# A change to a kernel

A Trainium2 kernel in raw Bass. Each change is traced through the code before it is run; then its result is given, and at the end why.

## The inputs

From the reference program:

~~~python
D_MODEL = 1024
BATCH = 1
SEQ = 256
DEPTH = 2
CHUNK = 64
Q_BLOCK = 128
EPS = 1e-6
NEG_INF = -1e30
GM_WIDTH = 512
GM_GROUPS = 4
GM_CH = GM_WIDTH // GM_GROUPS
GM_SPAN = 128
MLA_HEADS = 4
MLA_Q_RANK = 256
MLA_KV_RANK = 128
MLA_NOPE = 128
MLA_ROPE = 64
MLA_V = 128
ROPE_THETA = 10000.0
DIFF_HEADS = 4
DIFF_HEAD = 64
DIFF_V = 2 * DIFF_HEAD
REL_BUCKETS = 32
REL_MAX_DIST = 128
N_BRANCH = 3
BRANCH_WIDTH = 512
FFN_DENSE = 2816
N_EXPERTS = 8
TOP_K = 2
FFN_EXPERT = 3584
N_DENSE = (DEPTH + 1) // 2
N_MOE = DEPTH // 2
A_COLS = 2 * GM_WIDTH
C_Q_COLS = DIFF_HEADS * 2 * DIFF_HEAD
C_K_COLS = DIFF_HEADS * 2 * DIFF_HEAD
C_V_COLS = DIFF_HEADS * DIFF_V
IN_SIZES = (A_COLS, MLA_Q_RANK, MLA_KV_RANK, MLA_ROPE, C_Q_COLS, C_K_COLS, C_V_COLS)
IN_SPLITS = tuple(int(v) for v in np.cumsum(IN_SIZES)[:-1])
IN_WIDTH = int(sum(IN_SIZES))
kernel_name = 'hybrid_gmlp_mla_diffattn_moe_encoder'
~~~

The reference program's inputs, by name, type and shape:

~~~text
x: float32 [1, 256, 1024]
g_mix: float32 [2, 1024]
w_in: float32 [2, 1024, 3008]
gm_ln_g: float32 [2, 512]
gm_ln_b: float32 [2, 512]
gm_w_s: float32 [2, 4, 128, 128]
gm_b_s: float32 [2, 4, 128]
mla_g_cq: float32 [2, 256]
mla_g_ckv: float32 [2, 128]
mla_w_uq: float32 [2, 256, 768]
mla_w_ukv: float32 [2, 128, 1024]
diff_lq1: float32 [2, 64]
diff_lk1: float32 [2, 64]
diff_lq2: float32 [2, 64]
diff_lk2: float32 [2, 64]
diff_g_sub: float32 [2, 128]
rel_bias: float32 [32, 4]
w_gate: float32 [2, 3, 1024, 1024]
b_gate: float32 [2, 3, 1024]
w_branch: float32 [2, 3, 512, 1024]
w_o: float32 [2, 1024, 1024]
g_ffn: float32 [2, 1024]
ffn_w1: float32 [1, 1024, 2816]
ffn_w3: float32 [1, 1024, 2816]
ffn_w2: float32 [1, 2816, 1024]
moe_router: float32 [1, 1024, 8]
moe_w1: float32 [1, 8, 1024, 3584]
moe_w3: float32 [1, 8, 1024, 3584]
moe_w2: float32 [1, 8, 3584, 1024]
g_final: float32 [1024]
~~~

## The kernel

This version passes the check below. Parts that the changes do not touch are left out, as marked.

~~~python
import math
from contextlib import ExitStack
import concourse.bass as bass
from concourse import mybir
F32 = mybir.dt.float32
F32R = mybir.dt.float32r
I32 = mybir.dt.int32
ALU = mybir.AluOpType
ACT = mybir.ActivationFunctionType
AX = mybir.AxisListType
P = 128
TOKENS, D, DEPTH = 256, 1024, 2
NB = TOKENS // P
KD = D // P
# ... lines 15 to 20 left out
HD = 64
# ... lines 22 to 28 left out
SLOT = P
EXTRA = 2 * TOKENS // (SLOT + 1)
SLOTS = NE + EXTRA
# ... lines 32 to 63 left out
R_FFN = R_MIX + DEPTH * KD
R_CQ = R_FFN + DEPTH * KD
# ... lines 66 to 69 left out
G_ROUTE = R_FFN + KD
# ... lines 71 to 85 left out
G_O = 18
# ... lines 87 to 115 left out
    bank = USES[at][1]
# ... lines 117 to 119 left out
def encoder(nc, ins, out):
    ctx = ExitStack()
    with ctx:
        arena_bytes = 212480
        base = -(-nc.sbuf_base // 512) * 512
        ctx.enter_context(nc.sbuf_tensor("arena", [P, arena_bytes // 4], F32))
# ... lines 126 to 139 left out
        X = keep("X", [P, NB, D])
# ... lines 141 to 143 left out
        hhi = keep("hhi", [P, KD, TOKENS], F32R)
        hlo = keep("hlo", [P, KD, TOKENS], F32R)
        hT = at("hT", over_h, [P, KD, TOKENS])
# ... lines 147 to 160 left out
        nrs = keep("nrs", [P, 5, NB])
        nrq = keep("nrq", [P, NB])
        st = keep("st", [P, 18, 8])
        rt = keep("rt", [P, KD, NE])
# ... lines 165 to 242 left out
        hehi = w("hehi", o, [P, KD, SLOT], F32R)
        helo = w("helo", o + 4096, [P, KD, SLOT], F32R)
        Gm = w("Gm", o + 8192, [P, NB, SLOT])
# ... lines 246 to 266 left out
        qS = keep("qS", [P, NB, SLOTS + 1])
# ... lines 268 to 293 left out
        big = [ctx.enter_context(nc.psum_tensor(f"big{i}", [P, 2, 512], F32)) for i in range(2)]
        small = ctx.enter_context(nc.psum_tensor("small", [P, 4, 512], F32))
        def sem(name):
            return ctx.enter_context(nc.semaphore(name))
# ... lines 298 to 315 left out
        unit_done = sem("unit_done")
# ... lines 317 to 322 left out
        x_ready = sem("x_ready")
# ... lines 324 to 330 left out
        norm_hi = sem("norm_hi")
# ... lines 332 to 383 left out
        first_gather = sem("first_gather")
# ... lines 385 to 391 left out
        g_ready = sem("g_ready")
# ... lines 393 to 425 left out
        def mixer_unit(l, u):
# ... lines 427 to 432 left out
            elif g in G_GATES:
                n, half = divmod(G_GATES.index(g), 2)
                src = w_gate[l, n, 512 * j:512 * j + 512, 512 * half:512 * half + 512]
            elif g in G_BRS:
# ... lines 437 to 468 left out
        def turn_tiles(t):
            p, half = divmod(t, 2)
            part = slice(4 * half, 4 * half + 4)
            hi, lo = hidden_tiles(p)
            return hi[:, part, :], lo[:, part, :]
# ... lines 474 to 483 left out
        def _(sp):
            for b in range(NB):
                sp.dma_start(X[:, b, :], ins["x"][0, b * P:(b + 1) * P, :]).then_inc(x_in[b], 16)
            for u in range(NU):
# ... lines 488 to 493 left out
                if u >= RAW:
                    sp.wait_ge(unit_done, u - RAW + 1)
# ... lines 496 to 510 left out
            def load_expert(s, e, first=False):
                for n in range(UNITS):
                    if not first or n >= RING:
                        sp.wait_ge(eunit_done, UNITS * s + (n - RING + 1))
                    elif n == 0:
                        sp.wait_ge(merged_ready, 4 * DEPTH)
                    elif n == E_GATES:
                        sp.wait_ge(freed[3], nth_use((DEPTH - 1, "MT3"))[1])
                    elif n == E_GATES + E_MERGED:
                        sp.wait_ge(unit_done, NU)
# ... lines 521 to 530 left out
            for b in range(NB):
                sp.wait_ge(x_ready, 12 + 2 * b + 2)
# ... lines 533 to 535 left out
        def _(pool):
            pool.dma_start(rb[:, :], ins["rel_bias"]).then_inc(rel_in, 16)
            pool.dma_start(onehot[:, :], ins["onehot"]).then_inc(rel_in, 16)
            def gate_bias(l):
                bank, n = nth_use((l, "WS"))
                for i in range(6):
                    if i == 0:
                        pool.wait_ge(filled[bank], n)
                    elif i < 3:
                        pool.wait_ge(v_ready, l + 1)
                    else:
                        pool.wait_ge(gate_sum, 6 * l + i - 2)
                    part = slice(512 * (i % 2), 512 * (i % 2) + 512)
                    row = ins["b_gate"][l, i // 2:i // 2 + 1, part].to_broadcast([P, 512])
                    pool.dma_start(gbias[i % 3][:, :], row).then_inc(gbias_in[i % 3], 16)
            def middle_weights(l):
                row = ins["gm_ln_g"][l:l + 1, :].to_broadcast([P, GM])
                pool.dma_start(lng[:, :], row).then_inc(mix_in, 16)
                row = ins["gm_ln_b"][l:l + 1, :].to_broadcast([P, GM])
                pool.dma_start(lnb[:, :], row).then_inc(mix_in, 16)
                pool.dma_start(wuq[:, :, :], ins["mla_w_uq"][l].rearrange("(k p) n -> p k n", p=P)).then_inc(mix_in, 16)
                pool.dma_start(wukv[:, :], ins["mla_w_ukv"][l]).then_inc(mix_in, 16)
                pool.dma_start(wsr[:, :, :], ins["gm_w_s"][l].rearrange("g p q -> p g q")).then_inc(mix_in, 16)
            pool.wait_ge(raw_in[1], 16)
            for i, name in enumerate(("diff_lq1", "diff_lk1", "diff_lq2", "diff_lk2")):
# ... lines 561 to 567 stand in the diff
            line = bass.AP(bias_line, 0, [[0, P], [1, skew_row]])
            pool.dma_start(skew[:, :], line).then_inc(bias_out, 16)
            pool.wait_ge(bias_out, 16)
            width = 2 * TOKENS - 1
# ... lines 572 to 577 stand in the diff
            pool.wait_ge(zero_ready, 1)
            for s in range(SLOTS + 1):
                pool.wait_ge(unit_done, MIX_UNITS + 6 + 3 * s // 2)
                pool.dma_start(xs_all[SLOT * s:SLOT * s + SLOT, :], zeros[:, :]).then_inc(zeroed, 16)
            for s in range(NE - 1, SLOTS):
                pool.wait_ge(unit_done, MIX_UNITS + 6 + 3 * (s + SLOTS + 2 - NE) // 2)
                done = y_out if s == NE - 1 else zeroed
                pool.dma_start(y_all[SLOT * s:SLOT * s + SLOT, :], zeros[:, :]).then_inc(done, 16)
            pool.wait_ge(x_ready, 8)
            middle_weights(1)
            gate_bias(1)
            pool.wait_ge(freed[3], nth_use((DEPTH - 1, "MT3"))[1])
            row = ins["g_final"].rearrange("(a d) -> a d", a=1).to_broadcast([P, D])
            pool.dma_start(gfin[:, :], row).then_inc(fin_in, 16)
            for b in range(NB):
                pool.wait_ge(xn_ready[b], 1)
            pool.wait_ge(rows_ready, 1)
            for c in range(2):
                for b in range(NB):
                    pool.indirect_dma_start(xs_all[:, :], bass.IndirectOffsetOnAxis(ap=rowi[:, c, b:b + 1], axis=0),
                                            xn[:, b, :], None).then_inc(scattered, 16)
            pool.wait_ge(scattered, 16 * 2 * NB)
            def slot_in(s):
                pool.dma_start(xs, xs_all[bass.ds(SLOT * s, SLOT), :]).then_inc(xs_in, 16)
# ... lines 602 to 605 left out
            with pool.Fori(1, last + 1) as s:
                pool.wait_ge(marked, 2 * s - 1)
                pool.wait_ge(he_ready, 2 * s)
                pool.tensor_tensor(mark[:, :], eps[:, :], eps[:, :], ALU.add).then_inc(marked, 1)
                slot_in(s + 1)
                pool.wait_ge(marked, 2 * s)
                pool.wait_ge(y_ready, s)
                pool.tensor_tensor(mark[:, :], eps[:, :], eps[:, :], ALU.add).then_inc(marked, 1)
                pool.dma_start(y_all[bass.ds(SLOT * (s - 1), SLOT), :], ysb[:, :]).then_inc(y_out, 16)
            pool.wait_ge(marked, 2 * last + 1)
            pool.wait_ge(y_out, 16 * (last + 1))
            pool.tensor_tensor(mark[:, :], eps[:, :], eps[:, :], ALU.add).then_inc(marked, 1)
            for i in range(2 * NB):
                c, b = divmod(i, NB)
                if i:
                    pool.wait_ge(early_added, i)
                pool.indirect_dma_start(ysb[:, :], None, y_all[:, :],
                                        bass.IndirectOffsetOnAxis(ap=rowi[:, c, b:b + 1], axis=0)).then_inc(early_in, 16)
                pool.wait_ge(early_in, 16 * (i + 1))
                pool.tensor_scalar(ysb[:, :], ysb[:, :], chosen[:, 2 + c, b:b + 1], None, ALU.mult).then_inc(early_scaled, 1)
                pool.wait_ge(early_scaled, i + 1)
                pool.tensor_tensor(X[:, b, :], X[:, b, :], ysb[:, :], ALU.add).then_inc(early_added, 1)
        LQK_LOADS = 4
        MIX_LOADS = 5
# ... lines 630 to 636 stand in the diff
        def first_place(k):
            t = (small[:, 3, :], small[:, 2, :], small[:, 1, :], big[1][:, 0, :])[k // 2]
            return t[:, SLOT * (k % 2):SLOT * (k % 2) + SLOT]
        def gather_place(i, k):
            return big[i][:, 1, SLOT * k:SLOT * k + SLOT]
        def flat2(ap):
            return ap.rearrange("p a n -> p (a n)")
        @block.scalar
        def _(act):
            split = [0]
            def split_to(n):
                while split[0] <= min(n, NU - 1):
                    u = split[0]
                    _, kt, cols = units[u]
                    act.wait_ge(raw_in[u % RAW], 16 * (u // RAW + 1))
                    if u >= HI:
                        act.wait_ge(unit_done, u - HI + 1)
                    act.activation(whi[u % HI][:, 0:kt, 0:cols], raw[u % RAW][:, 0:kt, 0:cols],
                                   ACT.Copy).then_inc(hi_ready, 1)
                    split[0] += 1
            def turned_hi(n, gain, half):
                for k in range(4 * half, 4 * half + 4):
                    act.wait_ge(norm_turned, 4 * n + k // 2 + 1)
                    act.activation(hhi[:, k, :], norm_place(n, k), ACT.Copy,
                                   scale=pcol[:, gain + k:gain + k + 1]).then_inc(norm_hi, 1)
            def squares_of(n):
                for half in range(2):
                    for b in range(NB if n else 1):
                        if n:
                            act.wait_ge(x_ready, 4 * n - 4 + 2 * half + b + 1)
                        part = slice(512 * half, 512 * half + 512)
                        i = act.activation(xn[:, b, part], X[:, b, part], ACT.Square,
# ... lines 669 to 702 left out
            def gate(l, i):
                n, half = divmod(i, 2)
                part = gates[n][:, :, 512 * half:512 * half + 512]
                act.wait_ge(gate_sum, 6 * l + i + 1)
                act.activation(part, part, ACT.Tanh, scale=0.5).then_inc(gate_done[G_GATES[i] % 2], 1)
            def mixer(l):
                u0 = l * LAYER0_UNITS
                norm(2 * l, R_MIX + KD * l, u0)
                split_to(u0 + 4)
                act.wait_ge(unit_done, group_end(l, G_DQ))
                act.activation(flat2(qdT[:, :, :]), flat2(big[0][:, :, :]), ACT.Copy).then_inc(qd_ready, 1)
                split_to(u0 + 8)
                act.wait_ge(unit_done, group_end(l, G_C))
                act.wait_ge(rs_ready, 2 * l + 1)
                for b in range(NB):
                    i = act.activation(csb[:, b, :], big[0][:, b, 0:CW], ACT.Copy, scale=nrs[:, 2 * l, b:b + 1])
# ... lines 719 to 726 left out
                act.wait_ge(unit_done, group_end(l, G_V))
                for b in range(NB):
                    i = act.activation(vsb[:, b, :], big[0][:, b, :], ACT.Gelu_apprx_tanh, scale=nrs[:, 2 * l, b:b + 1],
# ... lines 730 to 732 left out
                act.wait_ge(unit_done, group_end(l, G_U))
                for b in range(NB):
                    i = act.activation(usb[:, b, :], big[1][:, b, :], ACT.Gelu_apprx_tanh, scale=nrs[:, 2 * l, b:b + 1])
# ... lines 736 to 852 left out
            def slot(s, first=False):
                for n in range(UNITS):
                    if first and n == EHI - 1:
                        act.wait_ge(logits_done, 1)
                    if first and n == EARLY:
                        act.wait_ge(unit_done, NU)
                    if first and n == 5:
                        act.wait_ge(lmax_ready, 1)
                        for b in range(NB):
                            i = act.activation(ex[:, b, :], lg[:, b, :], ACT.Exp, bias=lmax[:, b:b + 1],
                                               scale=nrs[:, 3, b:b + 1])
# ... lines 864 to 869 left out
                    for p in range(PAIRS):
                        if n == unit_end(p, 0) + 4:
# ... lines 872 to 874 left out
                            act.activation(hid[:, 0:pair_width(p)], flat2(big[0][0:SLOT, :, :])[:, 0:pair_width(p)],
# ... lines 876 to 888 left out
            act.wait_ge(unit_done, NU - 3)
            unit_hi(0, 0)
            act.activation(warm[:, 3:4], eps[:, :], ACT.Sqrt)
            def squares(b):
                for half in range(2):
                    act.wait_ge(x_ready, 8 + 2 * b + half + 1)
                    part = slice(512 * half, 512 * half + 512)
                    i = act.activation(xn[:, b, part], X[:, b, part], ACT.Square, accum_out=nss[:, 3, half, b:b + 1])
# ... lines 897 to 908 left out
            act.wait_ge(unit_done, NU - 2)
            unit_hi(0, 1)
            act.wait_ge(rs_ready, 4)
            for b in range(NB):
                act.activation(xn[:, b, :], X[:, b, :], ACT.Copy, scale=nrs[:, 3, b:b + 1]).then_inc(xn_ready[b], 1)
            for k in range(KD):
                act.wait_ge(first_gather, k // 2 + 1)
                a = act.activation(hehi[:, k, :], first_place(k), ACT.Copy, scale=pcol[:, G_ROUTE + k:G_ROUTE + k + 1])
# ... lines 917 to 930 left out
            for i in range(4):
                b, half = divmod(i, 2)
                act.wait_ge(spread_added, i + 1)
                part = slice(512 * half, 512 * half + 512)
                a = act.activation(xn[:, b, part], X[:, b, part], ACT.Square, accum_out=nss[:, 4, half, b:b + 1])
                if half:
                    a.then_inc(ss_ready, 1)
                if i >= 2:
                    last_scale(i - 2)
            for b in range(NB):
                act.wait_ge(x_ready, 12 + 2 * b + 1)
                act.dma_start(out[0, b * P:(b + 1) * P, 0:512], xn[:, b, 0:512]).then_inc(out_done, 16)
            act.wait_ge(out_done, 16 * 2 * NB)
        @block.vector
        def _(dve):
            steps = [0]
            def own(ins):
                steps[0] += 1
                ins.then_inc(dve_step, 1)
                dve.wait_ge(dve_step, steps[0])
            split = [0]
            def split_to(n):
                while split[0] <= min(n, NU - 1):
                    u = split[0]
                    _, kt, cols = units[u]
                    dve.wait_ge(hi_ready, u + 1)
                    dve.tensor_tensor(wlo[u % RAW][:, 0:kt, 0:cols], raw[u % RAW][:, 0:kt, 0:cols],
                                      whi[u % HI][:, 0:kt, 0:cols].bitcast(F32), ALU.subtract).then_inc(lo_ready, 1)
# ... lines 959 to 965 stand in the diff
            def variance(n):
                dve.wait_ge(ss_ready, n + 1)
                dve.tensor_tensor(nvar[:, n, :], nss[:, n, 0, :], nss[:, n, 1, :], ALU.add).then_inc(var_ready, 1)
            def norm_scale(n):
                dve.wait_ge(sd_ready, n + 1)
                dve.reciprocal(nrs[:, n, :], nsd[:, n, :]).then_inc(rs_ready, 1)
                dve.wait_ge(rs_ready, n + 1)
            def scale_taken(n):
                dve.wait_ge(rsb_made, n + 1)
                own(dve.tensor_copy(rsb, small[:, 3, 0:TOKENS]))
            def norm(n, gain, u):
                if n == 0:
                    dve.wait_ge(x_in[1], 16)
                    for half in range(2):
                        part = slice(512 * half, 512 * half + 512)
                        i = dve.tensor_tensor_reduce(xn[:, 1, part], X[:, 1, part], X[:, 1, part], 1.0, 0.0,
                                                     ALU.mult, ALU.add, nss[:, 0, half, 1:2])
                    own(i)
                    variance(n)
                    dve.wait_ge(cols_in, 16)
                    turned_lo(n, gain, 0)
                    norm_scale(n)
                    split_to(u)
                    turned_lo(n, gain, 1)
# ... lines 990 to 994 left out
                if n != 1:
                    own(dve.tensor_scalar(nrq[:, :], nrs[:, n, :], DIFF_SCALE, None, ALU.mult))
# ... lines 997 to 1005 left out
            def negated_max(scores, dst, c, keys):
                return dve.tensor_reduce(dst, scores[:, :, c:c + keys], AX.X, ALU.max, negate=True)
# ... lines 1008 to 1032 left out
            def gate(l, i):
                n, half = divmod(i, 2)
                dve.wait_ge(unit_done, group_end(l, G_GATES[i]))
                dve.wait_ge(gbias_in[i % 3], 16 * (2 * l + i // 3 + 1))
                for b in range(NB):
                    g = dve.scalar_tensor_tensor(gates[n][:, b, 512 * half:512 * half + 512], big[G_GATES[i] % 2][:, b, :],
                                                 nrs[:, 2 * l, b:b + 1], gbias[i % 3][:, :], ALU.mult, ALU.add)
                g.then_inc(gate_sum, 1)
            def mixer(l):
                u0 = l * LAYER0_UNITS
                norm(2 * l, R_MIX + KD * l, u0)
                if l == 0:
                    split_to(0)
                    dve.wait_ge(bias_made, 1)
                    dve.tensor_copy(tv[:, :], big[1][0:HEADS, 0, 0:2 * TOKENS - 1]).then_inc(bias_taken, 1)
# ... lines 1048 to 1052 left out
                    for i in range(DEPTH):
                        for j in range(2):
                            part = slice(HD * i, HD * i + HD)
                            d = dve.tensor_tensor_reduce(csq[:, i, HD * j:HD * j + HD], lqk[:, 2 * j, part],
                                                         lqk[:, 2 * j + 1, part], 1.0, 0.0, ALU.mult, ALU.add,
# ... lines 1058 to 1061 left out
                dve.wait_ge(unit_done, group_end(l, G_DK))
                dve.tensor_tensor(kdT[:, :, :], flat2(big[1][:, :, :]).rearrange("p (h n) -> p h n", h=HEADS),
# ... lines 1064 to 1085 left out
                dve.wait_ge(unit_done, group_end(l, G_DV))
                for b in range(NB):
                    d = dve.tensor_scalar(dv[:, b, :], big[1][:, b, :], nrs[:, 2 * l, b:b + 1], None, ALU.mult)
# ... lines 1089 to 1188 left out
                def branch(i):
# ... lines 1190 to 1192 left out
                    dve.wait_ge(unit_done, group_end(l, g))
# ... lines 1194 to 1197 left out
                    part = slice(512 * half, 512 * half + 512)
                    dst = merged[:, :, part] if n == 0 else term[:, :, :]
                    if i > 2:
                        dve.wait_ge(merged_ready, 4 * l + i - 2)
                    dve.scalar_tensor_tensor(dst, gates[n][:, :, part], 1.0, big[pr][:, :, :],
                                             ALU.add, ALU.mult).then_inc(br_read[pr], 1)
                    if n:
                        dve.wait_ge(br_read[pr], 3 * l + reads)
                        dve.tensor_tensor(merged[:, :, part], merged[:, :, part], term[:, :, :],
# ... lines 1207 to 1241 left out
                if l:
                    dve.memset(ones[:, :], 1.0)
                    dve.memset(qS[:, :, :], -1.0)
                    dve.memset(gS[:, :, :], 0.0)
                def add(b, g):
                    if b == 0:
                        dve.wait_ge(first_block, 4 * l + g - G_O + 1)
                    else:
                        dve.wait_ge(unit_done, group_end(l, g))
                    part = X[:, b, 512 * (g - G_O):512 * (g - G_O) + 512]
                    dve.tensor_tensor(part, part, big[g % 2][:, b, :], ALU.add).then_inc(x_ready, 1)
                def tokens_taken(b):
                    dve.wait_ge(norm_turned, 12 + 2 * b + 2)
                    for k in range(4, KD):
# ... lines 1256 to 1271 left out
            def dense():
                norm(1, R_FFN, MIX_UNITS)
                scale_taken(1)
                for f in range(FSTEPS):
# ... lines 1276 to 1279 left out
                    dve.wait_ge(unit_done, b + 2)
                    dve.tensor_tensor(fsil[:, 0:nt, :], flat2(big[0][:, :, :])[:, 0:n].rearrange("p (t n) -> p t n", t=nt),
                                      bc(rsb, 1, [P, nt, TOKENS]), ALU.mult).then_inc(fz_ready, 1)
                    split_to(b + 5)
                    dve.wait_ge(unit_done, b + 4)
                    dve.wait_ge(fsil_ready, f + 1)
                    dve.tensor_tensor(flat2(fh[:, 0:nt, :]), flat2(fsil[:, 0:nt, :]), flat2(big[1][:, :, :])[:, 0:n],
# ... lines 1287 to 1292 left out
                for half in range(2):
                    for b in range(NB):
                        if b == 0:
                            dve.wait_ge(first_block, 2 + half + 1)
                        else:
                            dve.wait_ge(unit_done, LAYER0_UNITS - 1 + half)
                        if half and b:
                            turned_lo(2, R_MIX + KD, 0)
                            split_to(LAYER0_UNITS)
                        part = X[:, b, 512 * half:512 * half + 512]
                        dve.scalar_tensor_tensor(part, small[:, 2 * b + half, :], nrs[:, 1, b:b + 1], part,
                                                 ALU.mult, ALU.add).then_inc(x_ready, 1)
# ... lines 1305 to 1311 left out
            dense()
            mixer(1)
            variance(3)
            dve.wait_ge(logits_done, 1)
            dve.tensor_copy(lgT[:, :], big[0][0:NE, 0, 0:TOKENS]).then_inc(lgt_ready, 1)
            dve.wait_ge(logits_turned, 1)
            own(dve.tensor_copy(lg[:, :, :], small[:, 1, 0:NB * NE].rearrange("p (b e) -> p b e", b=NB)))
            low = bc(tab[:, T_LOW:T_LOW + NE * NE].rearrange("p (e f) -> p e f", e=NE), 1, [P, NB, NE, NE])
            mine = bc(lg[:, :, :], 3, [P, NB, NE, NE])
            other = bc(lg[:, :, :], 2, [P, NB, NE, NE])
            p1, p2 = (t[:, :, :].rearrange("p b (e f) -> p b e f", e=NE) for t in (pair, pair2))
            dve.tensor_tensor(p1, other, mine, ALU.is_gt)
            own(dve.tensor_tensor(p2, other, mine, ALU.is_equal))
            own(dve.tensor_tensor(p2, p2, low, ALU.mult))
            own(dve.tensor_tensor(p1, p1, p2, ALU.add))
            own(dve.tensor_reduce(rank[:, :, :], p1, AX.X, ALU.add))
            dve.tensor_scalar(sel[:, :, :], rank[:, :, :], 2.0, None, ALU.is_lt).then_inc(sel_ready, 1)
            own(dve.tensor_reduce(lmax[:, :], lg[:, :, :], AX.X, ALU.max, negate=True))
            norm_scale(3)
            dve.tensor_tensor(lmax[:, :], lmax[:, :], nrs[:, 3, :], ALU.mult).then_inc(lmax_ready, 1)
            dve.wait_ge(pos_done, 1)
            places = small[:, 1, 0:NB * NE].rearrange("p (b e) -> p b e", b=NB)
            own(dve.scalar_tensor_tensor(pos[:, :, :], places, 1.0, sel[:, :, :], ALU.add, ALU.mult))
            own(dve.tensor_scalar(qS[:, :, 0:NE], pos[:, :, :], -1.0, None, ALU.add))
# ... lines 1336 to 1343 stand in the diff
                    i = dve.tensor_tensor(of_last[:, j, :, :], part[:, :, 0:SLOTS], bc(is_last[:, :], 1, [P, NB, SLOTS]), ALU.mult)
                own(i)
                own(dve.tensor_reduce(in_last[:, :, :], of_last[:, :, :, :], AX.X, ALU.add))
                for b in range(NB):
                    i = dve.tensor_scalar(Gg[:, b, :], iota, in_last[:, 0, b:b + 1], in_last[:, 1, b:b + 1],
                                          ALU.is_equal, ALU.mult)
                i.then_inc(gg_ready, 1)
            def gathered(s, i):
                dve.wait_ge(hehi_ready, 2 * (s - 1) + i + 1)
                for k in range(4):
                    c = G_ROUTE + 4 * i + k
                    d = dve.scalar_tensor_tensor(helo[:, 4 * i + k, :], gather_place(i, k), pcol[:, c:c + 1],
                                                 hehi[:, 4 * i + k, :].bitcast(F32), ALU.mult, ALU.subtract)
                d.then_inc(he_ready, 1)
            def gate_values():
                dve.wait_ge(lexp_ready, 1)
                dve.wait_ge(sel_ready, 1)
                own(dve.tensor_tensor(ex[:, :, :], ex[:, :, :], sel[:, :, :], ALU.mult))
                own(dve.tensor_reduce(lsum[:, :], ex[:, :, :], AX.X, ALU.add))
                own(dve.reciprocal(lrec[:, :], lsum[:, :]))
                for b in range(NB):
                    i = dve.tensor_scalar(gS[:, b, 0:NE], ex[:, b, :], lrec[:, b:b + 1], None, ALU.mult)
                own(i)
            thr = tab[:, T_THR:T_THR + NM].rearrange("p (e r) -> p e r", r=MORE)
            thr1 = tab[:, T_THR:T_THR + NM]
            def extra_slots():
# ... lines 1370 to 1372 left out
                dve.tensor_reduce(meta[:, EXTRA:EXTRA + 1], need[:, :], AX.X, ALU.add)
# ... lines 1374 to 1376 left out
                own(dve.tensor_reduce(idx[:, :], mm[:, :, :], AX.X, ALU.add))
                for i in range(EXTRA):
                    d = dve.scalar_tensor_tensor(pick[:, i, :], idx[:, :], float(i), need[:, :], ALU.is_equal, ALU.mult)
                own(d)
                own(dve.tensor_tensor(tmp[:, :, :], pick[:, :, :], bc(tab[:, T_EID:T_EID + NM], 1, [P, EXTRA, NM]), ALU.mult))
                dve.tensor_reduce(meta[:, 0:EXTRA], tmp[:, :, :], AX.X, ALU.add)
            def extra_places():
                for b in range(NB):
                    i = dve.tensor_tensor(qm[:, b, :], qS[:, b, 0:NE], thr1, ALU.subtract)
                own(i)
                for j, part in enumerate((qm[:, :, :], gS[:, :, 0:NE])):
                    for b in range(NB):
                        i = dve.tensor_tensor(tmp2[:, j, b, :, :], pick[:, :, :], bc(part[:, b, :], 1, [P, EXTRA, NM]), ALU.mult)
                own(i)
                dve.tensor_reduce(qS[:, :, NE:SLOTS], tmp2[:, 0, :, :, :], AX.X, ALU.add)
                own(dve.tensor_reduce(gS[:, :, NE:SLOTS], tmp2[:, 1, :, :, :], AX.X, ALU.add))
                dve.tensor_copy(metai[:, 0:EXTRA + 1], meta[:, 0:EXTRA + 1]).then_inc(routed, 1)
            def destinations():
                places = qS[:, :, 0:NE]
# ... lines 1396 to 1403 left out
                for c in range(2):
                    dve.scalar_tensor_tensor(mine_t[:, c, :, :], rank[:, :, :], float(c), over[:, :, :],
                                             ALU.is_equal, ALU.mult)
                    i = dve.scalar_tensor_tensor(mine_t[:, 2 + c, :, :], rank[:, :, :], float(c), gS[:, :, 0:NE],
                                                 ALU.is_equal, ALU.mult)
                own(i)
                own(dve.tensor_reduce(chosen[:, :, :], mine_t[:, :, :, :], AX.X, ALU.add))
# ... lines 1411 to 1415 left out
            for k in range(KD):
                dve.wait_ge(first_hehi, k // 2 + 1)
                d = dve.scalar_tensor_tensor(helo[:, k, :], first_place(k), pcol[:, G_ROUTE + k:G_ROUTE + k + 1],
# ... lines 1419 to 1426 left out
            def slot(s, first=False):
                for n in range(UNITS):
# ... lines 1429 to 1440 left out
                    for p in range(PAIRS):
                        if n == unit_end(p, 1) + 3:
# ... lines 1443 to 1445 left out
                            dve.tensor_tensor(hid[:, cols], hid[:, cols], flat2(big[1][0:SLOT, :, :])[:, cols],
                                              ALU.mult).then_inc(act_done, 1)
                    for t in range(HE):
                        if n == TAKEN[t]:
                            turned(s, t)
                    if n in HE_TAKEN:
                        gathered(s + 1, HE_TAKEN.index(n))
            slot(0, first=True)
            dve.wait_ge(routed, 1)
            last = dve.value_load(metai[0:1, EXTRA:EXTRA + 1], min_val=NE - 1, max_val=SLOTS - 1)
            with dve.Fori(1, last + 1) as s:
                slot(s)
            dve.wait_ge(early_added, 2 * NB)
            def last_sum(b):
                dve.wait_ge(ss_ready, 4 + b + 1)
                dve.tensor_tensor(nvar[:, 4, b:b + 1], nss[:, 4, 0, b:b + 1], nss[:, 4, 1, b:b + 1],
                                  ALU.add).then_inc(var_ready, 1)
            for i in range(4):
                b, half = divmod(i, 2)
                dve.wait_ge(spread_done, i + 1)
                part = X[:, b, 512 * half:512 * half + 512]
                dve.tensor_tensor(part, part, big[half][:, b, :], ALU.add).then_inc(spread_added, 1)
                if i == 2:
                    last_sum(0)
            dve.wait_ge(fin_in, 16)
# ... lines 1471 to 1479 stand in the diff
        def _(pe):
            ident = tab[:, T_ID:T_ID + P]
            def with_high(o, sh, sl, mh, start, **kw):
                pe.matmul(o, sh, mh, start=start, stop=False, **kw)
                return pe.matmul(o, sl, mh, start=False, stop=False, **kw)
            def with_low(o, sh, ml, stop, **kw):
                return pe.matmul(o, sh, ml, start=False, stop=stop, **kw)
            def token_unit(u, outs, ahi, alo, k0, first, last, tell=False, between=None):
                _, kt, cols = units[u]
                def high(b):
                    for k in range(kt):
                        with_high(outs[b][:, 0:cols], ahi[:, k0 + k, b * P:b * P + P], alo[:, k0 + k, b * P:b * P + P],
                                  whi[u % HI][:, k, 0:cols], first and k == 0)
                def low(b):
                    for k in range(kt):
                        i = with_low(outs[b][:, 0:cols], ahi[:, k0 + k, b * P:b * P + P], wlo[u % RAW][:, k, 0:cols],
                                     last and k == kt - 1)
                    return i
                pe.wait_ge(hi_ready, u + 1)
                high(0)
                if tell:
                    if between is not None:
                        between()
                    pe.wait_ge(lo_ready, u + 1)
# ... lines 1504 to 1512 left out
                i.then_inc(unit_done, 1)
            def token_pair(us, outs, ahi, alo, k0, between):
                for b in range(NB):
                    for half, u in enumerate(us):
# ... lines 1517 to 1527 left out
                        i.then_inc((first_block, unit_done)[b], 1)
            def feature_unit(u, pr, ahi, alo, k0, first, last, lows=None, between=None):
                _, kt, cols = units[u]
                def place(n):
                    return big[pr][:, n // 2, 256 * (n % 2):256 * (n % 2) + 256]
                for part in ((0, 2), (2, kt)) if u == 0 else ((0, kt),):
                    if part[1] < kt:
# ... lines 1535 to 1537 left out
                    for n in range(cols // P):
                        for k in range(*part):
# ... lines 1540 to 1543 left out
                            pe.matmul(place(n), w_of, ahi[:, k0 + k, :], start=start, stop=False, skip_group_check=True)
                            pe.matmul(place(n), w_of, alo[:, k0 + k, :], start=False, stop=False, skip_group_check=True)
# ... lines 1546 to 1548 left out
                for n in range(cols // P):
                    for k in range(kt):
                        i = pe.matmul(place(n), wlo[u % RAW][:, k, n * P:n * P + P], ahi[:, k0 + k, :], start=False,
                                      stop=last and k == kt - 1, skip_group_check=True)
                i.then_inc(unit_done, 1)
# ... lines 1554 to 1556 left out
                                 None if lows is None else lows + 4 * j, None if j else between)
            def tokens(l, g, after=None):
                for j in range(2):
                    if j and after is not None:
                        after()
                    token_unit(l * LAYER0_UNITS + last_unit(g) - 1 + j, [big[g % 2][:, b, :] for b in range(NB)],
                               hhi, hlo, 4 * j, j == 0, j == 1)
            def branch(l, i, between=None):
                token_unit(l * LAYER0_UNITS + last_unit(G_BRS[i]), [big[G_BRS[i] % 2][:, b, :] for b in range(NB)],
                           bhi[i // 2], blo[i // 2], 0, True, True, between=between)
            def turn(o, src, n=P):
                return pe.transpose(o, src, ident[0:n, 0:n])
            def take(l, use):
                bank, n = nth_use((l, use))
                if n > 1:
                    pe.wait_ge(freed[bank], n - 1)
                return bank
            def wait_out(l, *uses):
                for use in uses:
                    bank, n = nth_use((l, use))
                    pe.wait_ge(freed[bank], n)
            def brief():
                pe.matmul(small[:, 3, 0:P], ident, ident, start=True, stop=True)
            def busy(count, o=small[:, 3, :]):
                for _ in range(count):
                    pe.matmul(o, ident, tab[:, 0:512], start=True, stop=True)
            def half_turned(n, half):
                for b in range(NB):
                    pe.wait_ge(x_ready, 4 * n - 4 + 2 * half + b + 1)
                    for k in range(4 * half, 4 * half + 4):
                        i = turn(norm_place(n, k)[:, P * b:P * b + P], X[:, b, k * P:k * P + P])
                        if b and k % 2:
                            i.then_inc(norm_turned, 1)
            def scale_turned(n):
                pe.wait_ge(rs_ready, n + 1)
                for b in range(NB):
                    i = turn(small[:, 3, P * b:P * b + P], nrs[:, n, b:b + 1].to_broadcast([P, P]))
                i.then_inc(rsb_made, 1)
            def probs_turn(l, use, src):
                bank = take(l, use)
                for c in range(3):
                    i = turn(small[:, bank, c * P:c * P + P], src[:, c * P:c * P + P])
                i.then_inc(filled[bank], 1)
            PIECES = ((0, 0, 0), (1, 0, 1), (1, 1, 2))
            def turn_six(l, use, srcs):
                bank = take(l, use)
                for c, src in enumerate(srcs):
                    i = turn(small[:, bank, c * P:c * P + P], src)
                i.then_inc(filled[bank], 1)
            def diff_products(l, j):
                for i in range(4 * j, 4 * j + 4):
                    bank, h, r = take(l, f"D{i}"), i // 2, HD * (i % 2)
                    for b, (c, keys) in enumerate(BLOCK_COLS):
                        m = pe.matmul(small[:, bank, c:c + keys], qdT[r:r + HD, h, b * P:b * P + P],
                                      kdT[r:r + HD, h, 0:keys], start=True, stop=True)
                    m.then_inc(filled[bank], 1)
# ... lines 1613 to 1632 left out
            def tokens_turned(b):
                pe.wait_ge(x_ready, 8 + 2 * b + 2)
                for k in range(KD):
                    i = turn(turned_place(b, k), X[:, b, k * P:k * P + P])
                    if k % 4 == 3:
                        i.then_inc(norm_turned, 1)
            def logits(b):
                for k in range(KD):
                    pe.wait_ge((xt_act, xt_dve)[k // 4], 4 * b + k % 4 + 1)
                    i = pe.matmul(big[0][0:NE, 0, P * b:P * b + P], rt[:, k, :], hT[:, k, P * b:P * b + P], start=k == 0,
                                  stop=k == KD - 1)
                return i
            def mixer(l):
                if l == 0:
                    for b in range(NB):
                        pe.wait_ge(x_in[b], 16)
                        for k in range(KD):
                            i = turn(norm_place(0, k)[:, P * b:P * b + P], X[:, b, k * P:k * P + P])
# ... lines 1651 to 1653 left out
                    pe.matmul(big[1][0:HEADS, 0, 0:2 * TOKENS - 1], rb[:, :], onehot[:, :], start=True,
                              stop=True).then_inc(bias_made, 1)
                    for _ in range(3):
                        pe.matmul(big[1][:, 1, 0:P], ident, ident, start=True, stop=True)
                features(l, G_DQ, 2 * KD * l, (lambda: half_turned(2, 1)) if l else None)
# ... lines 1659 to 1722 left out
                for h in range(HEADS):
                    bank = take(l, f"M{h}")
                    for b, (c, keys) in enumerate(BLOCK_COLS):
                        pe.matmul(small[:, bank, c:c + keys], qnT[:, h, b * P:b * P + P], kT[:, h, 0:keys],
                                  start=b == 0, stop=False, skip_group_check=True)
                for h in range(HEADS):
                    bank, r = nth_use((l, f"M{h}"))[0], ROPE * (h % 2)
                    for b, (c, keys) in enumerate(BLOCK_COLS):
                        m = pe.matmul(small[:, bank, c:c + keys], qrT[r:r + ROPE, h // 2, b * P:b * P + P],
                                      krT[r:r + ROPE, 0:keys], start=False, stop=True, skip_group_check=True)
# ... lines 1733 to 1778 left out
                for j in range(2):
                    if j and l:
                        wait_out(l, "MT2", "MT3")
                        token_pair([LAYER0_UNITS + group_units(g)[1] for g in (G_O, G_O + 1)],
                                   [[big[half][:, b, :] for b in range(NB)] for half in range(2)], hhi, hlo, 4,
                                   lambda: tokens_turned(0))
                        continue
                    for g in (G_O, G_O + 1):
# ... lines 1787 to 1791 left out
                        token_unit(l * LAYER0_UNITS + group_units(g)[j], [big[g % 2][:, b, :] for b in range(NB)],
                                   hhi, hlo, 4 * j, j == 0, j == 1, tell=bool(j),
                                   between=(lambda: half_turned(1, 0)) if j and g == G_O + 1 else None)
            def dense():
                for f in range(FSTEPS + 1):
                    if f < FSTEPS:
                        b = ffn_base(f)
                        for m in range(2):
# ... lines 1800 to 1802 left out
                            for j in range(2):
                                feature_unit(b + 2 * m + j, m, hhi, hlo, 4 * j, j == 0, j == 1, KD + 4 * j if first else None,
# ... lines 1805 to 1839 left out
            def slot(s, first=False):
                for n in range(UNITS):
# ... lines 1842 to 1845 left out
                    elif not first and n in (0, 2):
# ... lines 1847 to 1849 left out
                    if m == 2:
# ... lines 1851 to 1853 left out
                        elif n == unit_end(0, 2) - 3:
# ... lines 1855 to 1858 left out
                    out = big[m] if m < 2 else small
                    xhi, xlo = (hehi, helo) if m < 2 else hidden_tiles(p)
                    first_t, last_t = (0, KD - 1) if m < 2 else (0 if p == 0 else -1, tiles * q + tiles - 1 if n == UNITS - 1 else -1)
# ... lines 1862 to 1883 left out
                        for half in halves:
                            i = low(half, k)
                    i.then_inc(eunit_done, 1)
                    if n == GATES_TURNED and first:
                        pe.wait_ge(gg_ready, 1)
                        pe.wait_ge(alo_ready, 4)
                        for b in range(NB):
                            i = turn(small[0:SLOT, 2, b * P:b * P + P], Gg[:, b, :])
                        i.then_inc(gt_done, 1)
                    for t in range(HE):
                        if n != TURNS[t]:
                            continue
                        pe.wait_ge(act_done, PAIRS * s + t // 2 + 1)
                        if t == 4 and first:
                            pe.wait_ge(gt_ready, 1)
                        if t == HE - 1:
                            pe.wait_ge(alo_ready, HE * s + HE - 1)
                        for k in range(4):
                            c = 512 * (t % 2) + k * P
                            i = turn(small[:, turn_bank(t), SLOT * k:SLOT * k + SLOT], hid[:, c:c + P], SLOT)
                        i.then_inc(hid_turned, 1)
                    if n == GATHERED:
                        pe.wait_ge(xs_in, 16 * (s + 1))
                        for j in range(2):
# ... lines 1908 to 1919 stand in the diff
            with pe.Fori(1, last + 1) as s:
                slot(s)
            pe.wait_ge(he_ready, 2 * last + 2)
            for b in range(NB):
                for half in range(2):
                    pe.wait_ge(y_half, half + 1)
                    pe.matmul(big[half][:, b, :], GT[:, b, :], ysb[:, 512 * half:512 * half + 512],
                              start=True, stop=True).then_inc(spread_done, 1)
def constants():
    import numpy as np
    t = np.zeros((P, T_W), np.float32)
    i = np.arange(P)
    t[:, T_ID:T_ID + P] = np.eye(P)
    t[:, T_TRI:T_TRI + P] = i[:, None] < i[None, :]
    t[:, T_IOTA:T_IOTA + SLOT] = np.arange(SLOT)
    e = np.arange(NE)
    t[:, T_LOW:T_LOW + NE * NE] = (e[None, :] < e[:, None]).reshape(-1)
    m = np.arange(NM)
    t[:, T_THR:T_THR + NM] = (m % MORE + 1) * SLOT
    t[:, T_EID:T_EID + NM] = m // MORE
    t[:, T_TRIM:T_TRIM + NM * NM] = (m[None, :] < m[:, None]).reshape(-1)
    inv = np.float32(10000.0) ** (-np.arange(0, ROPE, 2, dtype=np.float32) / np.float32(ROPE))
    ang = np.arange(TOKENS, dtype=np.float32)[:, None] * inv.astype(np.float32)[None, :]
    for b in range(NB):
# ... lines 1944 to 1976 left out
~~~

## The check

Each version is built for the chip and then run in the instruction-level simulator with its race detector on. The run must end, and the outputs must be finite and agree with the reference within bounds. A version can fail by a data race, a semaphore race, a deadlock, NaN or inf, wrong values, a read of memory that it has not written, or a refusal by the build. The simulator fills memory that was never written with NaN and refuses most reads of bytes that still belong to an earlier tile. The race detector takes semaphore waits and drains, with what follows from them, as order. Queue order serves between TensorE's matmuls and transposes, except in the row-tile case below; on another engine it does not order a compute instruction's write after an earlier compute instruction's read, whatever the distance. It also counts as data races, when nothing orders them, two engines on one PSUM bank and 32-partition quadrant, reads included; two matmuls from different row tiles of one tiling mode into one bank and quadrant; and two Pool instructions in which different Q7 cores both read or both write the same 16 partitions, the cores being counted from each operand's start partition. A wait on an engine's compute instruction covers its earlier compute instructions. Most reads of SBUF or PSUM bytes last written under another tensor's name are refused, padding included.

## Change 1, to the kernel above

~~~diff
--- before.py
+++ after.py
@@ -561,7 +561,6 @@
                 src = ins[name].rearrange("(a l) d -> a (l d)", a=1).to_broadcast([P, DEPTH * HD])
                 pool.dma_start(lqk[:, i, :], src).then_inc(lqk_in, 16)
             pool.dma_start(rt[:, :, :], ins["moe_router"][0].rearrange("(k p) e -> p k e", p=P)).then_inc(router_in, 16)
-            middle_weights(0)
             pool.wait_ge(bias_taken, 1)
             pool.dma_start(bias_line[:, :], tv[:, :]).then_inc(bias_row, 16)
             pool.wait_ge(bias_row, 16)
@@ -572,6 +571,8 @@
             for b, (c, keys) in enumerate(((0, P), (P, TOKENS))):
                 src = bass.AP(skew, TOKENS - 1 - b * P, [[skew_row - 1, P], [width, HEADS], [1, keys]])
                 pool.dma_start(bmask[:, :, c:c + keys], src).then_inc(bias_in, 16)
+            pool.wait_ge(unit_done, 6)
+            middle_weights(0)
             gate_bias(0)
             pool.wait_ge(x_ready, 4)
             pool.memset(zeros[:, :], 0.0).then_inc(zero_ready, 1)
@@ -630,7 +631,7 @@
         BLOCK_COLS = ((0, P), (P, TOKENS))
         def norm_place(n, k):
             if n == 2:
-                return (big[1][:, k // 2, :] if k < 4 else small[:, 2 * (k // 2) - 4, :])[:, 256 * (k % 2):256 * (k % 2) + 256]
+                return (big[1][:, 0, :], big[1][:, 1, :], small[:, 0, :], small[:, 2, :])[k % 4][:, 256 * (k // 4):256 * (k // 4) + 256]
             return small[:, k // 2, 256 * (k % 2):256 * (k % 2) + 256]
         def turned_place(b, k):
             return small[:, 2 * b + k // 4, P * (k % 4):P * (k % 4) + P]
@@ -959,7 +960,9 @@
                     split[0] += 1
             def turned_lo(n, gain, half):
                 for k in range(4 * half, 4 * half + 4):
-                    if k % 2 == 0:
+                    if n == 2:
+                        dve.wait_ge(norm_hi, KD * n + k + 1)
+                    elif k % 2 == 0:
                         dve.wait_ge(norm_hi, KD * n + k + 2)
                     dve.scalar_tensor_tensor(hlo[:, k, :], norm_place(n, k), pcol[:, gain + k:gain + k + 1],
                                              hhi[:, k, :].bitcast(F32), ALU.mult, ALU.subtract).then_inc(norm_lo, 1)
@@ -1336,8 +1339,8 @@
             iota = tab[:, T_IOTA:T_IOTA + SLOT]
             def picked():
                 for b in range(NB):
-                    i = dve.tensor_scalar(Gm[:, b, :], iota, qS[:, b, 0:1], nrs[:, 3, b:b + 1], ALU.is_equal, ALU.mult)
-                i.then_inc(g_ready, 1)
+                    dve.tensor_scalar(Gm[:, b, :], iota, qS[:, b, 0:1], nrs[:, 3, b:b + 1], ALU.is_equal,
+                                      ALU.mult).then_inc(g_ready, 1)
             def gated():
                 own(dve.tensor_scalar(is_last[:, :], iota[:, 0:SLOTS], meta[:, EXTRA:EXTRA + 1], None, ALU.is_equal))
                 for j, part in enumerate((qS, gS)):
@@ -1471,9 +1474,9 @@
             for b in range(NB):
                 dve.wait_ge(sd_ready, 4 + b + 1)
                 own(dve.reciprocal(nrs[:, 4, b:b + 1], nsd[:, 4, b:b + 1]))
-                if b == 0:
-                    last_sum(1)
                 for part in (slice(0, 512), slice(512, 1024)):
+                    if b == 0 and part.start:
+                        last_sum(1)
                     dve.scalar_tensor_tensor(xn[:, b, part], X[:, b, part], nrs[:, 4, b:b + 1], gfin[:, part], ALU.mult,
                                              ALU.mult).then_inc(x_ready, 1)
         @block.tensor
@@ -1908,12 +1911,13 @@
                             for k in range(4):
                                 i = turn(gather_place(j, k), xs[:, (4 * j + k) * P:(4 * j + k + 1) * P])
                             i.then_inc(gather_done, 1)
-            pe.wait_ge(g_ready, 1)
-            for k in range(KD):
-                for b in range(NB):
-                    i = pe.matmul(first_place(k), X[:, b, k * P:k * P + P], Gm[:, b, :], start=b == 0, stop=b == NB - 1)
-                if k % 2:
-                    i.then_inc(first_gather, 1)
+            for b in range(NB):
+                pe.wait_ge(g_ready, b + 1)
+                for k in range(KD):
+                    i = pe.matmul(first_place(k), X[:, b, k * P:k * P + P], Gm[:, b, :], start=b == 0 and k % 2 == 0,
+                                  stop=b == NB - 1, skip_group_check=True)
+                    if b and k % 2:
+                        i.then_inc(first_gather, 1)
             slot(0, first=True)
             pe.wait_ge(routed, 1)
             last = pe.value_load(metai[0:1, EXTRA:EXTRA + 1], min_val=NE - 1, max_val=SLOTS - 1)
~~~

### Trace

1. The diff, in order.
   - `middle_weights(0)` moves from before the `bias_taken` wait to after the `bmask` DMAs, behind a new `pool.wait_ge(unit_done, 6)`. It touches lng, lnb, wuq, wukv, wsr and mix_in.
   - `norm_place(2, k)` now picks its bank by `k % 4` (big1 bank 0, big1 bank 1, small 0, small 2) and its half by `k // 4`.
   - `turned_lo` for n == 2 waits norm_hi for k+1 each time.
   - `picked` raises g_ready once per b.
   - `last_sum(1)` moves after the first output part of b = 0.
   - The first gather loops b outermost, with new start flags and g_ready waits.

2. Late `middle_weights(0)`: can Pool and PE wait on each other? unit_done 6 means that the first six units are done. `tokens` and the feature groups use `big[g % 2]` and two units a group, and ACT's order is G_DQ, then G_C. The printed readers before that point use hhi, hlo, wuq-free projections and the bias line. The bias DMAs are issued before the new wait, so bias_in does not depend on unit 6. `gate_bias(0)` waits for the filled bank of "WS", which needs wsr, and it still follows `middle_weights(0)`. The mix_in waits are in omitted lines; nothing printed needs those five loads before unit 6. The load counts are unchanged, so mix_in totals stay at 5 × 16 for the layer. No cycle is visible.

3. `norm_place(2, k)`, written by `half_turned(2, 0)`. Before the change k = 0..3 lay in big1 banks 0 and 1 only. Now k = 0 is big1 bank 0, k = 1 is big1 bank 1, k = 2 is small bank 0 and k = 3 is small bank 2, all at columns 0:256. Half 1 puts k = 4..7 at columns 256:512 of the same four banks.

4. What do small banks 0 and 2 hold at that moment? The end of `dense` on VectorE reads `small[:, 2 * b + half, :]`, adds it into X and increments x_ready. By hand:
   - half 0, b 0: bank 0, x_ready 5, after first_block 3.
   - half 0, b 1: bank 2, x_ready 6, after `unit_done, LAYER0_UNITS - 1`.
   - half 1, b 0: bank 1, x_ready 7.
   - half 1, b 1: bank 3, x_ready 8.

5. What does `half_turned(2, 0)` wait for? `pe.wait_ge(x_ready, 4 * n - 4 + 2 * half + b + 1)` gives 5 for b = 0 and 6 for b = 1. In the b = 0 trip:
   - k = 0 and 1 write big1.
   - k = 2 writes small bank 0, whose reader incremented x_ready to 5. That is ordered.
   - k = 3 writes `small[:, 2, 0:128]`. Its reader is the add that makes x_ready 6. The wait at 5 does not cover it.

6. Does another wait order that write? The call site of `half_turned(2, 0)` is in omitted lines. VectorE runs `turned_lo(2, ..., 0)` before the last half-1 add, so these turns must be reachable without x_ready 8. `mixer(0)` prints the matching form, `between=(lambda: half_turned(1, 0))` inside the last unit. PE's other waits there are hi_ready and lo_ready for weight splits. VectorE increments x_ready to 5 as soon as first_block 3 arrives, before PE has finished the b = 1 part of that unit. So PE can pass the wait at 5 while VectorE has still to start or finish reading bank 2. unit_done tells VectorE that PE is done; it tells PE nothing about the read. Nothing printed carries x_ready 6 to PE before the k = 3, b = 0 transpose.

7. The consequence. The transpose overwrites columns 0:128 of token block 1's output sum without order against VectorE's read, on the same bank and all quadrants. By the Trainium skill's PSUM page, a TensorE write and a VectorE access to one bank and quadrant collide even at disjoint columns. Half 1 did not have this problem in the old layout: it used small 0 and 2 only after x_ready 7, when both had been read.

8. Half 1 of the new layout: `half_turned(2, 1)` writes columns 256:512 of banks that `turned_hi` and `turned_lo` read for half 0. It runs as `between` in the first G_DQ group of layer 1. That unit uses hhi and hlo for k = 0..3, and `lows` = 16 names norm_lo counts. Whether those waits precede `between` is in omitted lines, so this stays undecided and does not enter the verdict.

9. ACT against VectorE in `turned_lo(2)`: VectorE at k waits norm_hi 16 + k + 1, which ACT increments after finishing k. ACT may then read k + 1, which is another bank now that neighbours differ in `k % 4`. Since norm_turned rises after k = 1 and k = 3, PE at k = 2, 3 writes other banks than ACT reads at k = 0, 1. The shorter wait is sound.

10. First gather. Two k share a bank: k = 0, 1 in small 3, up to k = 6, 7 in big1 bank 0. At b = 0 the even k has start=True, which clears the bank's bits, and writes columns 0:128. The odd k has start=False on cleared bits at columns 128:256 and overwrites. At b = 1 all have start=False and add, because the bits are set. No further start falls between. The sums are right, consistent with the skill's rule of one first flag per shared bank.

11. g_ready reaches 1 after Gm[:, 0] and 2 after Gm[:, 1], and PE waits for b + 1. The `places` read of small bank 1 comes earlier on VectorE with its own wait, so g_ready 1 covers it. first_gather still rises four times, at b = 1 and odd k, matching `k // 2 + 1` in the readers.

12. `last_sum(1)` waits ss_ready 6. ACT reaches it at i = 3 after spread_added 4, and its `last_scale(0)` at i = 2 needs only var_ready from `last_sum(0)`. ACT does not wait for x_ready until after that loop, so no cycle forms. VectorE's first write goes to xn[:, 0, 0:512], whose ACT squares are covered by the sd_ready wait.

13. The gather, g_ready and final-norm edits close. The fault followed to the end is the k = 3 turn into small bank 2, which waits for x_ready 5 where the reader signals 6. It is missing order on every schedule, though values might survive by timing. The remaining doubt is an unseen wait at the call site. The forecast is a data race in PSUM between TensorE and VectorE.

Verdict before the run: it fails with a data race (chance of passing: 22 in 100).

### Result

The version failed with a data race.

~~~text
PsumBankConflict: PSUM bank conflict (core 0): DVE READ(small) and the earlier PE WRITE(small) both use PSUM bank 6, partitions 0-31, and nothing orders them: the earlier instruction is PE instruction #2425 and engine DVE is only synchronized with PE instructions through #2417.
Prior Instruction I-6583 :  PE Matmult out=[dt.float32@small_set+1024:[[2048, 128], [1, 128]]] in=[dt.float32@tab_56_set:[[659, 128], [1, 128]], dt.float32@X_49_set+384:[[2048, 128], [1, 128]]] start_tensor_calc=True stop_tensor_calc=True is_transpose=True tile_size=(128, 128) tile_position=(0, 0) 
Current Instruction I-3003 : DVE TensorScalarPtr wait:S[unit_done]>=69 out=[dt.float32@X_49_set+1024:[[2048, 128], [1, 512]]] in=[dt.float32@small_set+1024:[[2048, 128], [1, 512]], dt.float32@nrs_67_set+3:[[10, 128], [1, 1]], dt.float32@X_49_set+1024:[[2048, 128], [1, 512]]] op0=AluOpType.mult reverse0=False op1=AluOpType.add reverse1=False apply_transpose=False is_tensor_scalar_addr=False is_scalar_tensor_tensor=True is_tensor_tensor_scan=False negate_second_output=False  update:S[x_ready]++1
~~~

## Trying a fix

Step 5 found this: PE instruction #2425 is the k = 3, b = 0 turn into bank 6, `small[:, 2, :]`, behind x_ready 5, while the DVE add behind unit_done 69 that reads bank 6 raises x_ready to 6. Step 8's half 1 has the same slip in print: x_ready 7 precedes `turned_lo(2, ..., 0)`; x_ready 8 follows it.

~~~diff
--- before.py
+++ after.py
@@ -1588,4 +1588,6 @@
                     pe.wait_ge(x_ready, 4 * n - 4 + 2 * half + b + 1)
                     for k in range(4 * half, 4 * half + 4):
+                        if n == 2 and b == 0 and k in (3, 4):
+                            pe.wait_ge(x_ready, 6 + 2 * half)
                         i = turn(norm_place(n, k)[:, P * b:P * b + P], X[:, b, k * P:k * P + P])
                         if b and k % 2:
~~~

The k = 3 turn now follows the add that reads bank 6, and half 1 starts after VectorE has finished half 0 in the shared banks. No new cycle can form: the b = 1 trip of the same call already waits for 6 or 8, and the b = 0 turns raise nothing. The new bank map and the shorter norm_hi waits stay. The risk left is a fault hidden in the moved weight loads or the first gather. Chance of passing: 85 in 100.

The patched version passed the check.

The run confirms that the wait for 6 closes the reported gap; the patched version was not run on a chip. It cures the fault and gives up turning k = 3 before block 1's half 0 is added. Calling half 1 "the same slip" guesses at left-out lines: a norm_lo wait before `between` may already order it. Its wait for 8, untested alone, may be extra order, holding block 0's turns behind the last add.

## Why change 1 failed

The rule that decides is the check's: two engines on one PSUM bank and quadrant need an order. The Trainium skill's PSUM page agrees and reports error 1004 and wrong data. A chip would be harmed, because the transpose can also overwrite columns 0 to 127 of an unread sum.

Before the change, half 0 used only big1, and half 1 reached small 0 and 2 after x_ready 7, so the same wait was enough there.

The trace in hindsight. The forecast was right. Steps 4 and 5 decided it, and both hold. Step 6 rested on left-out lines for the call site of `half_turned(2, 0)`; the result settles that no hidden wait closed the gap. Step 8 stayed open on left-out lines, and no run decides whether half 1 raced; the patched version waits there for 8, which VectorE raises after its half 0 reads. Steps 2 and 12 also leaned on left-out lines (the mix_in waits, `last_scale`); the run of the patched version raises no objection to either.

To carry over. When PSUM tiles are remapped to other banks, recompute for each bank and each loop trip which semaphore value its last reader raises, and see that the value that trip's writer waits for, or another wait, orders the write after it; a staggered wait that fitted the old banks may be one short.
